# A change to a kernel

A Trainium2 kernel in raw Bass. Each change is traced through the code before it is run; then its result is given, and at the end why.

## The inputs

From the reference program:

~~~python
D_MODEL = 1024
BATCH = 1
SEQ = 256
DEPTH = 1
HG_HEADS = 8
HG_DK = 128
HG_DV = D_MODEL // HG_HEADS
HG_CHUNK = 32
NSA_HEADS = 8
NSA_GROUPS = 2
NSA_REP = NSA_HEADS // NSA_GROUPS
NSA_DK = 128
NSA_DV = 128
CMP_BLOCK = 32
CMP_STRIDE = 16
CMP_HIDDEN = 128
SLC_BLOCK = 64
SLC_TOPK = 16
WINDOW = 512
Q_BLOCK = 64
FORCE_SCORE = 1e4
REL_BUCKETS = 32
REL_MAX_DIST = 128
N_GROUPS = 4
EXP_PER_GROUP = 8
N_EXPERTS = N_GROUPS * EXP_PER_GROUP
TOPK_IN_GROUP = 2
D_EXPERT = D_MODEL // 2
MOE_BLOCK = 128
ALPHA = (2 * DEPTH) ** 0.25
BETA = (8 * DEPTH) ** -0.25
SPLITS = (HG_HEADS * HG_DK, HG_HEADS * HG_DK, HG_HEADS * HG_DV, HG_HEADS * HG_DV,
          NSA_HEADS * NSA_DK,
          NSA_GROUPS * NSA_DK, NSA_GROUPS * NSA_DV,
          NSA_GROUPS * NSA_DK, NSA_GROUPS * NSA_DV,
          NSA_GROUPS * NSA_DK, NSA_GROUPS * NSA_DV,
          3 * NSA_HEADS, D_MODEL, D_MODEL)
D_IN = sum(SPLITS)
N_MEM = 256
HEAD_DIM = 64
ATT_HEADS = 4
CONV_WIDTH = 384
def setup_inputs(seed=0):
    out = dict(first_inputs(seed))
    for name, value in second_inputs(seed + 1).items():
        if name != "x":
            out[name + "_2"] = value
    return out
def setup_inputs(seed=0):
    import zlib
    import numpy as np
    out = dict(_drawn_inputs(seed))
    spreads = {}
    factors = {'b_in': 4.49,
     'hg_lb_logits': 2.859,
     'hg_norm_w': 3.356,
     'cmp_pos_k': 8.0,
     'cmp_w1_k': 3.097,
     'cmp_b1_k': 64.0,
     'cmp_pos_v': 7.038,
     'cmp_b1_v': 8.0,
     'router_grp_b': 8.0,
     'router_exp_b': 3.375,
     'norm_mem_g_2': 8.0,
     'conv_b_2': 25.287,
     'conv_ln_b_2': 51.697,
     'k_k_2': 43.848,
     'lnx_g_2': 13.402,
     'lnx_b_2': 64.0,
     'conv_ln_g_2': 8.0,
     'k_a_2': 2.706,
     'norm_ffn_g_2': 6.839,
     'r_k_2': 2.795}
    for name, (base, spread) in spreads.items():
        noise = np.random.default_rng([zlib.crc32(name.encode()), seed]).standard_normal(out[name].shape)
        drawn = base * np.exp(spread * noise) if base else spread * noise
        out[name] = __import__('jax').numpy.asarray(drawn.astype(out[name].dtype))
    for name, factor in factors.items():
        out[name] = (out[name] * factor).astype(out[name].dtype)
    return out
~~~

## The kernel

This version passes the check below. Parts that the changes do not touch are left out, as marked.

~~~python
from contextlib import ExitStack
import numpy as np
import concourse.bass as bass
from concourse import mybir
F32 = mybir.dt.float32
ALU = mybir.AluOpType
ACT = mybir.ActivationFunctionType
AX = mybir.AxisListType
P = 128
D = 1024
KC = D // P
T = 256
TT = T // P
# ... lines 14 to 17 left out
BANKS = 8
# ... lines 19 to 21 left out
NE1, NE2, CAP = 32, 16, 32
# ... lines 23 to 27 left out
def pack(parts):
    cols, at = {}, 0
    for k, v in parts.items():
        cols[k] = (at, v.shape[1])
        at += v.shape[1]
    return cols, np.concatenate([v.astype(np.float32) for v in parts.values()], 1)
# ... lines 34 to 71 left out
CST, CST_A = constants()
MSK, MSK_A = scan_masks()
UP0 = 4
VA = dict(b=0, mg=52, l0=68, l1=76, hgn=84, nmix=92, nmem=100, nffn=108)
VB = dict(mu0=0, mu1=12, w0=24, a0=30, kk=36, ka=39, rk=42, lxg=45, lxb=48, cb=51, cg=54, cbb=57, b1k=60, b1v=61)
# ... lines 77 to 91 left out
def build(nc, A, out):
    with ExitStack() as ctx:
        def sb(name, n):
            return ctx.enter_context(nc.sbuf_tensor(name, [P, n], F32))
        sems = {}
        def S(name):
            if name not in sems:
                sems[name] = ctx.enter_context(nc.semaphore(name))
            return sems[name]
# ... lines 101 to 103 left out
        hTs = sb("hTs", 2048)
        cst = sb("cst", CST_A.shape[1])
# ... lines 106 to 112 left out
        nffn8 = sb("nffn8", KC)
        ps = ctx.enter_context(nc.psum_tensor("ps", [P, BANKS * 512], F32))
# ... lines 115 to 120 left out
        def v3(ap, b):
            return ap.rearrange("p (b c) -> p b c", b=b)
# ... lines 123 to 126 left out
        def mid(ap, n):
            return ap.unsqueeze(1).to_broadcast([ap.shape[0], n, ap.shape[1]])
        def last(ap, n):
            return ap.unsqueeze(len(ap.shape)).to_broadcast(list(ap.shape) + [n])
# ... lines 131 to 136 left out
        def bank(j, n=512, rows=P):
# ... lines 138 to 188 left out
        def slot(n, shape):
# ... lines 190 to 311 left out
        scoreT = hTs[0:NE2, 0:256]
# ... lines 313 to 321 left out
        XE1 = v3(arena(6)[:, 0:1024], KC)
        YE1, gain1 = arena(6)[:, 1024:1536], arena(6)[:, 1536:2048]
        alpha_eye = hTs[:, 0:128]
        part1, sum1 = hTs[0:64, 512:1024], arena(4)[0:64, 1024:1536]
        sg1, hid1 = hTs[0:CAP1, 1024:1536], hTs[0:CAP1, 1536:2048]
        def ring1(at):
            return at if at < 4 else at - 2
        def tile_at1(at, shape):
# ... lines 330 to 332 left out
            return slot(N1 + ring1(at), shape)
# ... lines 334 to 339 left out
        memn, memT = v3(arena(3), TT), v3(arena(7), KC)
# ... lines 341 to 391 left out
        def dbanks(d):
            return ps[:, 2048 * d:2048 * d + 2048].rearrange("p (b n) -> p b n", b=4)
        def dbank(d, b, o, n):
            return ps[:, 2048 * d + 512 * b + o:2048 * d + 512 * b + o + n]
        def msk(name, d=None, rows=P):
            a, n = MSK[name if d is None else f"{name}{d}"]
            return brow[0:rows, a:a + n]
        xf = v3(arena(0), TT)
        onep, gatep = v3(arena(1)[:, 0:1024], TT), v3(arena(1)[:, 1024:2048], TT)
        XE = v3(hTs[:, 0:1024], KC)
        gateR = v4(arena(4)[:, 1536:1792], TT, 4)
# ... lines 403 to 409 stand in the diff
        up_at += [ring[:, (N2 + m) % RING * TILE:(N2 + m) % RING * TILE + TILE] for m in range(3, 6)]
        up_slots = [v3(a, 4) for a in up_at]
        down_slots = [v3(AR[:, o:o + TILE], 4) for o in (12288, 16384)]
        up_loaded = [S(f"up{k}_loaded") for k in range(4)]
        down_loaded = [S(f"down{k}_loaded") for k in range(2)]
        aff, rank = v3(st[:, 72:104], TT), v3(st[:, 202:234], TT)
        amax, asum = st[:, 104:106], st[:, 106:108]
        affT, work, sel = (hTs[0:NE2, 256 * i:256 * i + 256] for i in range(1, 4))
        top8 = hTs[0:NE2, 1024:1032]
# ... lines 419 to 430 left out
        def _(sp):
            sp.dma_start(x, A["x"].rearrange("(t p) d -> p t d", p=P)).then_inc(S("x_loaded"), 16)
            def plain_tile(n):
# ... lines 434 to 439 left out
                dst = slot(n, shape)
# ... lines 441 to 486 left out
            with sp.Fori(0, NE1 // 4 - 2) as i:
# ... lines 488 to 520 left out
            with sp.Fori(0, (NE2 - 2) // 2) as i:
# ... lines 522 to 530 left out
            for m in range(2):
                sp.wait_ge(S("down2_tiles"), 2 * (NE2 - 2) + m + 1)
                down_tile(NE2 - 1, m)
            for i in range(4):
                sp.wait_ge(S("out_ready"), i + 1)
                c = slice(i % 2 * 512, i % 2 * 512 + 512)
# ... lines 537 to 539 left out
        def _(pool):
            def load(dst, src, name, **how):
                nc.gpsimd.dma_start(dst, src, **how).then_inc(S(name), 16)
            load(cst[:], A["cst"], "constants_loaded")
# ... lines 544 to 565 left out
            load(nffn8[:], A["norm_ffn_g_2"].rearrange("a (p k) -> p (a k)", p=P), "router_bias_loaded")
# ... lines 567 to 584 left out
            for h in range(HEADS):
                if h >= 2:
                    is_full(pool, jU(h - 2, 1))
                for t in range(TT):
                    nc.gpsimd.tensor_tensor(VM[:, h % 2, t], mid(V[:, t, h * P:(h + 1) * P], NC4),
                                            last(C("chunk"), P), ALU.mult).then_inc(S("vm_ready"), 1)
            rsqrt(st[:, 150:166], st[:, 150:166])
            pool.wait_ge(S("heads_normed"), 1)
            for t in range(TT):
                src = bass.AP(relrow.tensor, 255 - P * t, [[2 * T - 1, P], [P * 2 * T, HEADS], [1, T]])
# ... lines 595 to 609 left out
            def gather1(turn, at):
                late = not isinstance(turn, int)
                cols = bass.ds(turn * CAP1 + CAP1 * at, CAP1) if late else slice(CAP1 * at, CAP1 * at + CAP1)
                if late or at > 0:
                    pool.wait_ge(S("turned1"), turn + at)
                for t in range(TT):
                    ins = nc.gpsimd.tensor_copy(gateR[:, t], mid(gatep1[:, t, cols], 4))
                ins.then_inc(S("gate1_ready"), 1)
            fits = is_compact(pool)
            with pool.If(fits > 0):
# ... lines 620 to 622 left out
                with pool.Fori(0, (NE1 - 2) // 2) as i:
# ... lines 624 to 634 left out
            all_out(pool, "cols", 4)
# ... lines 636 to 643 left out
            for i, (o, n) in enumerate(((0, 40), (40, 56))):
                ins = ptt(taps[i], mid(msk("eye32"), n), last(tapc[:, o:o + n], CHUNK), ALU.mult)
# ... lines 646 to 665 left out
            ptt(CV, CV, mid(TMc, 3), ALU.subtract).then_inc(S("conv_centred"), 1)
            pool.wait_ge(S("conv_centred"), 1)
            ptt(CS, CV, CV, ALU.mult).then_inc(S("conv_centred"), 1)
            for p, pair in enumerate(PAIRS):
                for lev, m in enumerate(MERGES):
                    for d, t in pair:
                        mask = mid(msk(f"mergeT{m}_", d), HEADS6)
                        if lev == 0:
# ... lines 674 to 676 left out
                            ptt(b6(XT[d]), b6(XT[d]), mid(msk("eye32"), HEADS6), ALU.add)\
# ... lines 678 to 682 left out
                for d, t in pair:
                    pool.wait_ge(S("prep_ready"), 4 * p + 2 + d + 1)
                    if p:
                        pool.wait_ge(S("rg_out"), 4 * p - 1 + d)
                    ptt(DG[d].rearrange("p c (a n) -> p c a n", a=3),
                        msk("eye64").unsqueeze(1).unsqueeze(1).to_broadcast([P, NC4, 3, 64]),
                        last(decc[d].rearrange("p a c -> p c a"), 64), ALU.mult).then_inc(S("om_out"), 1)
            halves()
# ... lines 691 to 701 stand in the diff
        def _(act):
            act_n = [0]
            def link(ins):
                act_n[0] += 1
                ins.then_inc(S("act_step"), 1)
                act.wait_ge(S("act_step"), act_n[0])
            def ident_bias(dst, src, bias):
                return nc.scalar.activation(dst, src, ACT.Identity, bias=bias)
            act.wait_ge(S("c_loaded"), 16)
            nc.scalar.activation(ccol[:, 0:8], ccol[:, 0:8], ACT.Silu).then_inc(S("c_silu"), 1)
            def parts(j, dst, i):
                is_full(act, j)
                frees(nc.scalar.copy(dst[:, i // 2, (i % 2) * 512:(i % 2) * 512 + 512], bank(j)), j)
            act.wait_ge(S("modc_ready"), 1)
            for j in (0, 2):
                is_full(act, J("hT", j))
                for i in range(2):
                    k = 2 * j + i
                    ins = nc.scalar.activation(hT[:, k, :], v3(bank(J("hT", j)), 2)[:, i, :], ACT.Identity,
                                               bias=modc[:, k:k + 1], scale=modc[:, 8 + k:9 + k])
                frees(ins, J("hT", j))
            for i, r in enumerate(VROWS):
                is_full(act, J("cols", i))
                frees(nc.scalar.copy(colv[:, i * 128:i * 128 + r], bank(J("cols", i), r)), J("cols", i))
            all_out(act, "cols", 4)
            is_full(act, J("rel"))
            frees(nc.scalar.copy(relsb, bank(J("rel"), rows=HEADS)), J("rel"))
# ... lines 729 to 755 left out
            nc.scalar.activation(E[:], B[:], ACT.Exp, scale=-1.0).then_inc(S("exp_ready"), 1)
# ... lines 757 to 761 left out
            for i in range(2):
# ... lines 763 to 765 left out
                frees(nc.scalar.copy(hpart[:, i, :], bank(J("part", i), P)), J("part", i))
# ... lines 767 to 771 left out
            frees(nc.scalar.copy(kcmp, bank(J("kcmp"), 30)), J("kcmp"))
            is_full(act, J("vcmp"))
            frees(nc.scalar.copy(vcmp, v3(bank(J("vcmp"), 256, NBLK), 2)), J("vcmp"))
            for j in range(4):
# ... lines 776 to 778 left out
                for t in range(TT):
                    ins = nc.scalar.copy(KT[:, t, 2 * j * P:(2 * j + 2) * P].rearrange("p (h n) -> p h n", h=2),
                                         v4(bank(J("KT", j)), 2, 2)[:, :, t, :])
                frees(ins, J("KT", j))
            for h in range(HEADS):
# ... lines 784 to 788 left out
                ins = nc.scalar.copy(O[:, :, h, :], v3(bank(jO(h), 256), TT))
# ... lines 790 to 795 left out
            for j in range(4):
                is_full(act, J("OHT", j))
                for i in range(2):
                    ins = nc.scalar.activation(OHT[:, 2 * j + i, :], v3(bank(J("OHT", j)), 2)[:, i, :], ACT.Copy,
                                               scale=col(0, VA["hgn"] + 2 * j + i))
# ... lines 801 to 809 left out
            def carry(h):
                j = jT(h, 0)
                is_full(act, j)
                nc.scalar.copy(arena(1)[:, (h % 2) * 1024:(h % 2) * 1024 + 256], bank(j, 256))
                frees(nc.scalar.copy(arena(1)[0:NBLK, (h % 2) * 1024 + 256:(h % 2) * 1024 + 512],
                                     ps[0:NBLK, (j % BANKS) * 512 + 256:(j % BANKS) * 512 + 512]), j)
                j = jT(h, 1)
                is_full(act, j)
                frees(nc.scalar.copy(arena(1)[:, (h % 2) * 1024 + 512:(h % 2) * 1024 + 1024], bank(j)), j)
                j = jT(h, 2)
                is_full(act, j)
                frees(nc.scalar.copy(ONT[:, h, :], bank(j, 256)), j)
# ... lines 822 to 830 left out
            for j in range(4):
                is_full(act, J("memT", j))
                for i in range(2):
                    ins = nc.scalar.activation(memT[:, 2 * j + i, :], v3(bank(J("memT", j)), 2)[:, i, :], ACT.Copy,
                                               scale=col(0, VA["nmem"] + 2 * j + i))
                frees(ins, J("memT", j))
            for t in range(TT):
                is_full(act, J("vm", t))
                frees(nc.scalar.copy(vm[:, t, :], bank(J("vm", t), 256)), J("vm", t))
# ... lines 840 to 868 left out
            with act.If(fits > 0):
                for b in range(BANKS):
                    act.sem_inc(free[b], 2)
# ... lines 872 to 880 left out
                def turned_out(turn, at):
                    m = at % 2
                    act.wait_ge(S("turned1"), turn + (at + 1))
                    nc.scalar.copy(HT1, ps[:, m * 512:m * 512 + 512]).then_inc(S("hidT1_ready"), 1)
# ... lines 885 to 914 left out
            for j in (0, 2):
                is_full(act, J("h3T", j))
                for i in range(2):
                    ins = nc.scalar.activation(hT[:, 2 * j + i, :], v3(bank(J("h3T", j)), 2)[:, i, :], ACT.Copy,
                                               scale=col(0, VA["nmix"] + 2 * j + i))
                frees(ins, J("h3T", j))
            act.wait_ge(S("pads_ready"), 1)
            for j in range(6):
                is_full(act, J("in2", j))
                frees(nc.scalar.copy(PR[:, 2 * j:2 * j + 2, 1:257], v3(bank(J("in2", j)), 2)), J("in2", j))
# ... lines 925 to 929 left out
            nc.scalar.copy(CA[:, 2, :], b[0][:, 0, :])
# ... lines 931 to 933 left out
            def low_rank(name, dst, func, stack_col):
                for i in range(2):
                    j = J(name, i)
                    is_full(act, j)
                    for c in range(2 * i, min(3, 2 * i + 2)):
                        o = bank(j)[:, (c % 2) * 256:(c % 2) * 256 + 256]
                        if func is None:
                            ins = nc.scalar.copy(dst[:, c, :], o)
# ... lines 942 to 944 left out
            def decays(p, d):
# ... lines 946 to 948 left out
                nc.scalar.activation(KKIN[d], BP[d], ACT.Exp, scale=-DECAY)
                nc.scalar.activation(RIN[d][p], BI[d], ACT.Exp, scale=-DECAY)
                nc.scalar.activation(KIN[d], BI[d], ACT.Exp, scale=DECAY)
                nc.scalar.activation(decc[d], decc[d], ACT.Exp, scale=-DECAY).then_inc(S("decay_exps"), 1)
# ... lines 953 to 963 left out
            for t in range(TT):
                is_full(act, J("vt", t))
                frees(nc.scalar.copy(VTOK[:, t, :], bank(J("vt", t), 384)), J("vt", t))
# ... lines 967 to 969 left out
            frees(nc.scalar.copy(CA[:, 0:2, :], v3(bank(J("ca")), 2)), J("ca"))
            is_full(act, J("qa"))
            frees(nc.scalar.copy(qa, v3(bank(J("qa")), 2)), J("qa"))
            def mexp(h):
                act.wait_ge(S("mem_scores"), h + 1)
                for t in range(TT):
                    ins = nc.scalar.activation(mprob(h)[:, t, :], v3(bank(jM(f"S{h}")), TT)[:, t, :], ACT.Exp,
                                               bias=mmax[:, 2 * h + t:2 * h + t + 1], scale=0.125,
                                               accum_out=msum[:, 2 * h + t:2 * h + t + 1])
                frees(ins, jM(f"S{h}"))
            def mcarry(h):
                is_full(act, jM(f"T{h}"))
                frees(nc.scalar.copy(mprobT(h), v3(bank(jM(f"T{h}")), TT)), jM(f"T{h}"))
            def mout(i):
                is_full(act, jM(f"O{i}"))
                frees(nc.scalar.copy(MIX[:, i, :], bank(jM(f"O{i}"), 256)), jM(f"O{i}"))
# ... lines 986 to 996 left out
            frees(nc.scalar.activation(TMc, bank(jM("CM"), 256), ACT.Copy, scale=1.0 / 384), jM("CM"))
# ... lines 998 to 1001 left out
            frees(nc.scalar.activation(CS[:, 0, :], bank(jM("CR"), 256), ACT.Sqrt, bias=C("eps_conv"),
                                       scale=1.0 / 384), jM("CR"))
            mout(1)
            for p, pair in enumerate(PAIRS):
                for d, t in pair:
                    act.wait_ge(S("tok_full"), 6 * p + 3 * d + 1)
                    nc.scalar.copy(RHS[d][:, :, 0:64], v3(dbank(d, 2, 0, 384), 6)).then_inc(S("tok_out"), 1)
                    for i, (b, dst) in enumerate(((3, PTOK), (0, KTOK))):
                        act.wait_ge(S("tok_full"), 6 * p + 3 * d + i + 2)
                        nc.scalar.copy(dst[d], dbank(d, b, 0, 384)).then_inc(S("tok_out"), 1)
                for d, t in pair:
                    act.wait_ge(S("rhs_full"), 6 * p + d + 1)
                    nc.scalar.copy(RHS[d][:, :, 64:128], v3(dbank(d, 0, 0, 384), 6)).then_inc(S("solve_out"), 1)
                for lev in range(4):
                    for d, t in pair:
                        act.wait_ge(S("lev_full"), 16 * p + 4 * lev + 2 + d + 1)
                        nc.scalar.copy(X[d], dbank(d, 3, 192, 192)).then_inc(S("x_out"), 1)
                for d, t in pair:
                    for i in range(2):
                        act.wait_ge(S("rhs_full"), 6 * p + 2 + 2 * d + i + 1)
                        nc.scalar.activation(WU[d][:, 3 * i:3 * i + 3, :], v3(dbank(d, 1 + i, 0, 384), 3), ACT.Copy,
                                             scale=-1.0).then_inc(S("solve_out"), 1)
# ... lines 1024 to 1026 left out
                for s in range(NC4):
                    n = NC4 * p + s
                    for d, t in pair:
# ... lines 1030 to 1032 left out
                        nc.scalar.copy(HS[d][(n + 1) % 2], v3(dbank(d, chunk_at(d, s), 192, 192), 3))\
                            .then_inc(S("state_out"), 1)
            act.wait_ge(S("conv_normed"), 1)
            for c in range(3):
                ins = nc.scalar.activation(MIX[:, 2 + c, :], CV[:, c, :], ACT.Silu, bias=col(1, VB["cbb"] + c),
                                           scale=col(1, VB["cg"] + c))
            ins.then_inc(S("conv_ready"), 1)
            for i in range(2):
# ... lines 1041 to 1045 left out
                frees(nc.scalar.activation(c3(3072)[:, 2 * i:2 * i + n, :], v3(bank(j, 256 * n), n), ACT.Sqrt,
                                           bias=C("eps_group"), scale=1.0 / 64), j)
            for k in range(0, KC, 2):
                is_full(act, J("h4T", k))
                frees(nc.scalar.activation(hT[:, k, :], bank(J("h4T", k), 256), ACT.Copy,
                                           scale=col(0, VA["nffn"] + k)), J("h4T", k))
            nc.scalar.activation(st[0:1, 236:237], ident[0:1, 0:1], ACT.Exp)
            is_full(act, J("scoreT"))
            frees(nc.scalar.copy(scoreT, bank(J("scoreT"), T, NE2)), J("scoreT"))
            act.wait_ge(S("route_step"), 3)
            nc.scalar.activation(aff, aff, ACT.Exp).then_inc(S("route_exp"), 1)
            is_full(act, J("affT"))
# ... lines 1058 to 1069 stand in the diff
                    act.wait_ge(S("turned2"), i * 4 + (j + 2))
                    nc.scalar.copy(HT2, ps[:, (j % 2) * 512:(j % 2) * 512 + 512]).then_inc(S("hidT_ready"), 1)
                    act.wait_ge(S("down2_tiles"), i * 8 + (2 * j + 2))
                    nc.scalar.copy(YE, ps[:, 1024:1536]).then_inc(S("ye_ready"), 1)
            act.wait_ge(S("sum1_done"), NE2)
            nc.scalar.activation(XE[:], v3(ps[:, 3072:4096], KC), ACT.Square, accum_out=mv[:, 1, 0:1])\
                .then_inc(S("squared"), 1)
        @block.tensor
        def _(pe):
# ... lines 1079 to 1099 left out
            def mm(o, lhsT, rhs, start=True, stop=True):
                return nc.tensor.matmul(o, lhsT, rhs, start=start, stop=stop)
            def chunk_pair(name, i, wt, c0, src):
                products(job(name, i), wt, c0, src)
            def products(j, wt, c0, src, turned=None):
                for c in range(2):
                    for k in range(KC):
                        if turned and c == 0 and k % 2 == 0:
                            is_out(pe, J(turned, k // 2))
                        ins = mm(bank(j)[:, c * 256:c * 256 + 256], wt[:, k, c0 + c * P:c0 + (c + 1) * P],
                                 src[:, k, :], k == 0, k == KC - 1)
                fills(ins, j)
            def token_half(name, i, wt, c0, n, src, t, bias=None, o=None, j=None):
                j = job(name, i) if j is None else j
                o = bank(j, n) if o is None else o
                if bias is not None:
                    mm(o, ones_row, bias, True, False)
                for k in range(KC):
                    ins = mm(o, src[:, k, t * P:(t + 1) * P], wt[:, k, c0:c0 + n], bias is None and k == 0, k == KC - 1)
                return ins, j
            def transposes(name, src, strided=False):
                for j in range(4):
                    b = job(name, j)
                    for c in range(2):
                        for t in range(TT):
                            k = 2 * j + c
                            ins = nc.tensor.transpose(bank(b)[:, c * 256 + t * P:c * 256 + (t + 1) * P],
                                                      src[:, t, k::KC] if strided else src[:, t, k * P:(k + 1) * P], ident)
                    fills(ins, b)
            def half_transposes(name, src, ready, n, strided=False):
                js = [job(name, j) for j in range(n)]
                per = KC // n
                for t in range(TT):
                    pe.wait_ge(S(ready), t + 1)
                    for k in range(KC):
                        o = (k % per) * 256 + t * P
                        ins = nc.tensor.transpose(bank(js[k // per])[:, o:o + P],
                                                  src[:, t, k::KC] if strided else src[:, t, k * P:(k + 1) * P], ident)
# ... lines 1138 to 1141 left out
            def modulation(j, i, c, first, last):
                n = tile("ada")
                for k in range(KC):
                    q = k % 4
                    ins = mm(bank(j)[32 * q:32 * q + 32, :], c[:, k, 7 - i:39 - i], slot(n, (8, 512))[:, k, :],
                             first and k < 4, last and k >= 4)
                return ins
            def mod_rows(name, i0):
                for i in range(2):
                    j = job(name, i)
                    fills(mm(bank(j), C("fold")[:, i0 + i:i0 + i + 1].to_broadcast([P, P]), mod2), j)
# ... lines 1153 to 1161 left out
            for k in range(4):
                ins = mm(bank(j)[:, 4 * k:4 * k + 4], mod1[:, k * P:(k + 1) * P], C("fold")[:, 0:4])
            fills(ins, j)
            pe.wait_ge(S("vectors_loaded"), 16 * N_VEC)
            for i, r in enumerate(VROWS):
                j = job("cols", i)
# ... lines 1168 to 1170 left out
            fills(mm(bank(j, rows=HEADS), rel, onehot), j)
            all_out(pe, "hT", 4)
            for name in ("q", "f"):
                for i in range(2):
                    n = tile(name)
                    for c in range(2):
                        chunk_pair(name, 2 * i + c, slot(n, (8, 512)), 256 * c, hT)
            for name in ("v", "g"):
                for i in range(2):
                    n = tile(name)
                    for t in range(TT):
                        ins, j = token_half(name, 2 * i + t, slot(n, (8, 512)), 0, 512, hT, t)
                        fills(ins, j)
            for i in range(2):
                n = tile("nq")
                for c in range(2):
                    chunk_pair("nq", 2 * i + c, slot(n, (8, 512)), 256 * c, hT)
            n = tile("kvc")
            for c in range(2):
                chunk_pair("kvc", c, slot(n, (8, 512)), 256 * c, hT)
            for s in "sw":
                n = tile("kv" + s)
                chunk_pair("k" + s, 0, slot(n, (8, 512)), 0, hT)
                for t in range(TT):
                    ins, j = token_half("v" + s, t, slot(n, (8, 512)), 256, 256, hT, t)
# ... lines 1196 to 1198 left out
            for t in range(TT):
                ins, _ = token_half("gate", 0, slot(n, (8, 24)), 0, 24, hT, t, brow_at(n)[1][:, 0:24],
                                    bank(j)[:, 24 * t:24 * t + 24], j)
            fills(ins, j)
            for i in range(2):
# ... lines 1204 to 1206 left out
                for p in range(32):
                    q = p % 4
                    ins = mm(bank(j, P)[32 * q:32 * q + 32, :], blocks[i][:, 30 * p:30 * p + 32],
                             slot(n, (32, 128))[:, p, :], p < 4, p >= 28)
                fills(ins, j)
            for i in range(2):
                is_out(pe, J("part", i))
                j = job("hid", i)
                fills(mm(bank(j, 30), hpart[:, i, :], C("fold")), j)
# ... lines 1216 to 1396 left out
            with pe.If(fits > 0):
                for b in range(BANKS):
                    pe.sem_inc(full[b], 2)
# ... lines 1400 to 1483 left out
            def gather(g):
                cols = slice(0, P) if isinstance(g, int) else bass.ds(g * P, P)
# ... lines 1486 to 1512 left out
            def all_experts():
# ... lines 1514 to 1525 left out
                pe.sem_inc(S("first_done"), NE1)
# ... lines 1527 to 1670 left out
            def merge_first(p, d, lev):
                pe.wait_ge(S("om_out"), lev * 2 + (14 * p + 4 + d + 1))
                pe.wait_ge(S("x_out"), lev * 2 + (10 * p + d + 1))
                pe.sem_inc(S("level_begun"), 1)
# ... lines 1675 to 1679 left out
            def merge_second(p, d, lev):
                pe.wait_ge(S("lev_out"), lev * 4 + (16 * p + d + 1))
                pe.sem_inc(S("level_begun"), 1)
# ... lines 1683 to 1687 left out
            def solved(p, d):
# ... lines 1689 to 1691 left out
                for i in range(2):
                    for h in range(3 * i, 3 * i + 3):
                        for c in range(NC4):
                            tc = slice(32 * c, 32 * c + 32)
# ... lines 1696 to 1700 left out
            def reads(p, d):
                pe.wait_ge(S("solve_out"), 6 * p + 2 + 2 * d + 2)
                for h in range(HEADS6):
                    for c in range(NC4):
                        tc = slice(32 * c, 32 * c + 32)
                        ins = product(lane(d, c, h, 192, 32), WU[d][tc, h, 0:64], block32(PR_[d], c, unit(h)))
                ins.then_inc(S("qg_full"), 1)
            def decayed(p, d):
                pe.wait_ge(S("rg_out"), 4 * p + d + 1)
                for h in range(HEADS6):
                    for c in range(NC4):
                        tc = slice(32 * c, 32 * c + 32)
                        ins = product(lane(d, c, h, 0, 64), WU[d][tc, h, 0:64], PTOK[d][tc, 64 * h:64 * h + 64])
                ins.then_inc(S("qg_full"), 1)
            def additions(p, d, t):
                pe.wait_ge(S("rg_out"), 4 * p + 2 + d + 1)
                for i in range(2):
                    for h in range(HEADS6):
                        for c in range(NC4):
                            tc, hc = slice(32 * c, 32 * c + 32), slice(64 * h, 64 * h + 64)
                            a, b = (PTOK[d][tc, hc], WU[d][tc, h, 64:128]) if i == 0 else                                 (KTOK[d][tc, hc], VTOK[tc, t, hc])
                            ins = product(lane(d, c, h, 192, 64), a, b, i == 0 and h < 2)
                for i in range(2):
                    for h in range(HEADS6):
                        for c in range(NC4):
                            tc, hc = slice(32 * c, 32 * c + 32), slice(64 * h, 64 * h + 64)
# ... lines 1727 to 1730 left out
            def advance(p, d, s):
# ... lines 1732 to 1736 left out
                for h in range(HEADS6):
                    r, pc = slice(64 * (h % 2), 64 * (h % 2) + 64), h // 2
# ... lines 1739 to 1741 left out
                if n < 2 * NC4 - 1:
                    for h in range(HEADS6):
                        r, pc = slice(64 * (h % 2), 64 * (h % 2) + 64), h // 2
                        ins = product(lane(d, c, h, 192, 64), GB[d][r, c, 64 * pc:64 * pc + 64], H[r, pc, :], False)
                    ins.then_inc(S("step_full"), 1)
            for p, pair in enumerate(PAIRS):
# ... lines 1748 to 1756 left out
                with pe.Fori(0, 4) as lev:
# ... lines 1758 to 1776 left out
            def project(k0, k1):
                for n, js in outs:
                    for t, j in enumerate(js):
                        for k in range(k0, k1):
                            ins = mm(bank(j), MIX[:, k, t * P:(t + 1) * P], slot(n, (8, 512))[:, k, :], k == 0, k == 7)
# ... lines 1782 to 1789 left out
            for t in range(TT):
                for n, js in outs:
                    for k in range(5, KC):
                        ins = mm(bank(js[t]), MIX[:, k, t * P:(t + 1) * P], slot(n, (8, 512))[:, k, :], False, k == 7)
                    fills(ins, js[t])
            half_transposes("h4T", xf, "xf_ready", 8)
            n = tile("router2")
            logits("scoreT", "h4T", slot(n, (8, 16)), 16, 1)
            is_out(pe, J("scoreT"))
            j = job("aff")
            for t in range(TT):
                ins = nc.tensor.transpose(bank(j)[:, 16 * t:16 * t + 16], scoreT[:, t * P:(t + 1) * P],
                                          ident[0:NE2, 0:NE2])
# ... lines 1803 to 1805 left out
            for t in range(TT):
                ins = nc.tensor.transpose(bank(j, rows=NE2)[:, t * P:(t + 1) * P], aff[:, t, :], ident)
            fills(ins, j)
            assert J("affT") % BANKS < 4 and J("rankT") % BANKS < 4
            for b in range(4, 8):
                is_out(pe, max(q for q in range(turn[0]) if q % BANKS == b))
            for b in range(4, 8):
                nc.tensor.matmul(ps[:, b * 512:b * 512 + 512], ident, x[:, (b - 4) // 2, b % 2 * 512:b % 2 * 512 + 512],
                                 start=True, stop=True, skip_group_check=True)
            pe.wait_ge(S("place_ready"), 2)
            j = job("rankT")
# ... lines 1817 to 1836 stand in the diff
                        for g in range(2):
                            k = 4 * (m % 2) + 2 * half + g
                            pe.wait_ge(up_loaded[k // 2], i * 64 + (32 * (m // 2 + 1) + (16 if k < 2 else 0)))
                            wt.append(up_slots[k])
                        for k in range(4):
                            for q in range(4):
                                ins = mm(u[32 * q:32 * q + 32, :], XE[:, 4 * half + k, 32 * m:32 * m + 32],
                                         wt[q // 2][:, k, (q % 2) * 512:(q % 2) * 512 + 512],
# ... lines 1845 to 1847 left out
                    pe.wait_ge(S("gate_ready"), i * 4 + (m + 1))
                    for t in range(TT):
                        nc.tensor.transpose(u[:, 256 + t * P:256 + (t + 1) * P], gateR2[:, t].rearrange("p a n -> p (a n)"),
# ... lines 1851 to 1853 left out
                    ins.then_inc(S("turned2"), 1)
                    pe.wait_ge(S("hidT_ready"), i * 4 + (m + 1))
                    for part in range(2):
                        pe.wait_ge(down_loaded[part], i * 64 + (16 * (m + 1) + (16 if part == 0 else 0)))
                        for k in range(2):
                            for q in range(4):
                                half, f = q // 2, 2 * (q % 2) + k
                                ins = mm(ps[32 * q:32 * q + 32, 1024:1536],
# ... lines 1862 to 1866 left out
                    for t in range(TT):
                        for half in range(2):
                            b, r = 4 + 2 * t + half, slice(64 * half, 64 * half + 64)
                            ins = nc.tensor.matmul(ps[:, b * 512:b * 512 + 512], HT2[r, 256 + t * P:256 + (t + 1) * P],
                                                   YE[r, :], start=False, stop=True, skip_group_check=True)
                        ins.then_inc(S(f"sum{t}_done"), 1)
        @block.vector
        def _(dve):
# ... lines 1875 to 1888 left out
            cp = nc.vector.tensor_copy
# ... lines 1890 to 1918 left out
            def mod_columns(j, dst, shift, scale):
                is_full(dve, j)
                cp(dst[0], shift)
                ins = ts(dst[1], scale, 1.0, None, ALU.add)
                frees(ins, j)
                is_out(dve, j)
                dve.sem_inc(S("modc_ready"), 1)
            def sliding(dst, name):
                link(nc.vector.memset(dst, 0.0))
                say(cp(dst[:, :, 7], ccol[:, 0:8]), name)
# ... lines 1929 to 1949 left out
            all_out(dve, "cols", 4)
# ... lines 1951 to 1957 left out
            def rows_added(name, i, dst, row):
# ... lines 1959 to 1962 left out
                for t in range(TT):
# ... lines 1964 to 1967 left out
                    dve.sem_inc(S("bias_added"), 1)
# ... lines 1969 to 1977 left out
            for i in range(2):
                nc.vector.memset(blocks[i][:, 960:962], 0.0)
                for g in range(2):
                    src = kvc[:, 2 * i + g, :]
                    src = bass.AP(src.tensor, src.offset, [src.ap[0], [1, 32], [16, NBLK]])
                    ins = tt(v4(blocks[i][:, 0:960], 32, 2)[:, :, g, :], src, last(colv[:, 384 + 32 * i:416 + 32 * i], NBLK), ALU.add)
# ... lines 1984 to 1998 left out
            for h in range(HEADS):
# ... lines 2000 to 2002 left out
                for t in range(TT):
# ... lines 2004 to 2018 left out
                    if t == 1:
                        dve.sem_inc(free[j % BANKS], 1)
# ... lines 2021 to 2200 left out
            with dve.If(fits > 0):
# ... lines 2202 to 2207 left out
                def hidden1(turn, at):
                    u = ps[:, (at % 2) * 512:(at % 2) * 512 + 512]
                    dve.wait_ge(S("up_full"), turn * 4 + 4 * (at + 1))
                    cp(part1, u[64:128]).then_inc(S("part_ready"), 1)
# ... lines 2212 to 2215 left out
                def gained(turn, at):
                    dve.wait_ge(S("down1_full"), turn + (at + 1))
                    tt(YE1, ps[:, 1024:1536], gain1, ALU.mult).then_inc(S("ye1_out"), 1)
# ... lines 2219 to 2316 left out
            for i in range(2):
# ... lines 2318 to 2322 left out
                dve.sem_inc(S("kk_sums"), 1)
            def prepare(p, d, part):
# ... lines 2325 to 2357 left out
                else:
                    for a, b in ((PEND[d], PIN[d]), (KEND[d], KIN[d])):
                        ins = tt(a.rearrange("p a (c n) -> p (a c) n", c=NC4), b.rearrange("p a (c n) -> p (a c) n", c=NC4),
                                 last(decc[d].rearrange("p a c -> p (a c)"), CHUNK), ALU.mult)
# ... lines 2362 to 2387 left out
            def masked(dst, d, banks, o, name):
                a = dbanks(d)[:, banks, o:o + 96].rearrange("p b (a n) -> p b a n", a=3)
                m = msk(name, d).unsqueeze(1).unsqueeze(1).to_broadcast([P, 2, 3, CHUNK])
# ... lines 2391 to 2395 left out
            for p, pair in enumerate(PAIRS):
                for d, t in pair:
                    dve.wait_ge(S("prod_full"), 4 * p + d + 1)
                    masked(ATM, d, slice(1, 3), 0, "strictT").then_inc(S("prod_out"), 1)
                for d, t in pair:
                    dve.wait_ge(S("prod_full"), 4 * p + 2 + d + 1)
                    masked(BT, d, slice(0, 4, 3), 0, "strictT").then_inc(S("prod_out"), 1)
                    masked(KR, d, slice(0, 4, 3), 96, "uptoT").then_inc(S("prod_out"), 1)
# ... lines 2404 to 2406 left out
                for d, t in pair:
                    masked(PR_, d, slice(1, 3), 96, "uptoT").then_inc(S("prod_out"), 1)
                for lev in range(4):
                    for d, t in pair:
                        dve.wait_ge(S("lev_full"), 16 * p + 4 * lev + d + 1)
                        tt(b6(PONE[d]), b6(dbank(d, 3, 0, 192)), mid(msk("eye32"), HEADS6), ALU.add)\
# ... lines 2413 to 2429 left out
                else:
# ... lines 2431 to 2437 left out
                    say(tt(CV, CV, mid(CS[:, 0, :], 3), ALU.mult), "conv_normed")
                for d, t in pair:
# ... lines 2440 to 2443 left out
                    if p == 0:
                        ins = cp(y, in_banks(d, 384))
# ... lines 2446 to 2449 left out
            dve.sem_inc(S("y_done"), 1)
# ... lines 2451 to 2465 left out
            def second_residual(t):
                for i in range(2):
                    j = J("y2", 2 * i + t)
                    is_full(dve, j)
                    c = slice(512 * i, 512 * i + 512)
                    carried(tt(x[:, t, c], x[:, t, c], bank(j), ALU.add), j)
            rms_norm(xf, x, "xf_ready", second_residual)
            for k in range(1, KC, 2):
# ... lines 2474 to 2477 left out
            carried(cp(aff, v3(bank(j, 32), TT)), j)
            link(nc.vector.tensor_reduce(amax, aff, AX.X, ALU.max))
            say(tt(aff, aff, last(amax, NE2), ALU.subtract), "route_step")
# ... lines 2481 to 2483 left out
            say(tt(aff, aff, last(asum, NE2), ALU.mult), "aff_ready")
            is_out(dve, J("affT"))
            for r in range(CAP // 8):
                link(nc.vector.max(out=top8, in_=work))
                link(nc.vector.match_replace(out=work, in_to_replace=top8, in_values=work, imm_value=-1.0))
            link(ts(work, work, 0.0, None, ALU.is_lt))
            link(ts(affT, work, 0.0, 1.0, ALU.mult, ALU.add))
            link(nc.vector.tensor_tensor_scan(sel, affT, work, 0.0, ALU.mult, ALU.add))
            link(tt(sel, sel, work, ALU.mult))
            say(ts(sel, sel, -1.0, None, ALU.add), "place_ready")
# ... lines 2494 to 2499 stand in the diff
            dve.wait_ge(S("router_bias_loaded"), 48)
            for t in range(TT):
# ... lines 2502 to 2510 stand in the diff
            half_stats(v3(ps[:, 2048:4096], TT), 0)
            link(stt(rstd[:, 0:1], mv[:, 0, 0:1], mv[:, 0, 0:1], mv[:, 0, 1:2], ALU.mult, ALU.add))
            say(ts(rstd[:, 0:1], rstd[:, 0:1], 1e-6, None, ALU.add), "variance_ready")
            dve.wait_ge(S("squared"), 4)
            say(ts(rstd[:, 1:2], mv[:, 1, 0:1], 1.0 / 1024, 1e-6, ALU.mult, ALU.add), "variance_ready")
            dve.wait_ge(S("fg_loaded"), 32)
            for t in range(TT):
                dve.wait_ge(S("rstd_ready"), roots_asked() - 1 + t)
                for half in range(2):
                    b, c = 4 + 2 * t + half, slice(half * 512, half * 512 + 512)
                    stt(x[:, t, c], ps[:, b * 512:b * 512 + 512], rstd[:, t:t + 1], fg[half], ALU.mult, ALU.mult)\
# ... lines 2522 to 2533 left out
def kernel(**inputs):
# ... lines 2535 to 2540 left out
    fixed = {"cst": CST_A, "masks": MSK_A, "causal": causal(), "onehot": buckets()}
# ... lines 2542 to 2551 left out
~~~

## The check

Each version is built for the chip and then run in the instruction-level simulator with its race detector on. The run must end, and the outputs must be finite and agree with the reference within bounds. A version can fail by a data race, a semaphore race, a deadlock, NaN or inf, wrong values, a read of memory that it has not written, or a refusal by the build. The simulator fills memory that was never written with NaN and refuses most reads of bytes that still belong to an earlier tile.

## Change 1, to the kernel above

~~~diff
--- before.py
+++ after.py
@@ -403,7 +403,8 @@
         HT1 = arena(4)[:, 0:512]
         HT2, hid2 = vv[:, 0:512], vv[0:64, 512:1024]
         gateR2 = v4(cst[:, 128:384], TT, 4)
-        YE = hTs[:, 1024:1536]
+        YE, rows2 = hTs[:, 1024:1536], hTs[:, 1536:2048]
+        onehot2 = v3(cst[:, 384:448], TT)
         fg = (colv[:, 0:512], brow[:, 1024:1536])
         up_at = [ring[:, (N2 + m) % RING * TILE:(N2 + m) % RING * TILE + TILE] for m in range(3)]
         up_at += [AR[:, 8192:12288], AR[:, 4096:8192]]
@@ -691,11 +692,17 @@
             all_out(pool, "h4T", 8)
             load(fg[0], A["final_norm_g_2"][0, 0:512].partition_broadcast(P), "fg_loaded")
             pool.wait_ge(S("onehot_ready"), 2)
-            with pool.Fori(0, NE2 // 4) as i:
-                for j in range(4):
-                    pool.wait_ge(S("turned2"), i * 4 + (j + 1))
+            pool.wait_ge(S("turned2"), 1)
+            for t in range(TT):
+                ins = nc.gpsimd.tensor_copy(gateR2[:, t], mid(gatep[:, t, 0:CAP], 4))
+            ins.then_inc(S("gate_ready"), 1)
+            with pool.Fori(0, (NE2 - 1) // 3) as i:
+                for j in range(1, 4):
+                    cols = bass.ds(i * 96 + CAP * j, CAP)
+                    pool.wait_ge(S("turned2"), i * 3 + (j + 1))
+                    nc.gpsimd.tensor_copy(onehot2, onep[:, :, cols]).then_inc(S("onehot2_ready"), 1)
                     for t in range(TT):
-                        ins = nc.gpsimd.tensor_copy(gateR2[:, t], mid(gatep[:, t, bass.ds(i * 128 + 32 * j, 32)], 4))
+                        ins = nc.gpsimd.tensor_copy(gateR2[:, t], mid(gatep[:, t, cols], 4))
                     ins.then_inc(S("gate_ready"), 1)
             halves()
         @block.scalar
@@ -1058,12 +1065,9 @@
             frees(nc.scalar.copy(work, bank(J("affT"), T, NE2)), J("affT"))
             act.wait_ge(S("router_bias_loaded"), 48)
             with act.Fori(0, NE2 // 4) as i:
-                act.wait_ge(S("xe_full"), i + 1)
-                for k in range(4):
-                    ins = nc.scalar.activation(XE[:, k, :], ps[:, 1024 + 128 * k:1152 + 128 * k], ACT.Copy,
-                                               scale=nffn8[:, k:k + 1])
-                ins.then_inc(S("xe_ready"), 1)
                 for j in range(4):
+                    act.wait_ge(S("picked2"), i * 4 + (j + 1))
+                    nc.scalar.copy(rows2, ps[:, 1536:2048]).then_inc(S("rows2_out"), 1)
                     act.wait_ge(S("up2_tiles"), i * 8 + (2 * j + 2 + UP0))
                     nc.scalar.activation(hid2, ps[0:64, (j % 2) * 512:(j % 2) * 512 + 512], ACT.Silu)\
                         .then_inc(S("silu2_ready"), 1)
@@ -1817,20 +1821,27 @@
             for t in range(TT):
                 ins = nc.tensor.transpose(bank(j)[:, 16 * t:16 * t + 16], sel[:, t * P:(t + 1) * P], ident[0:NE2, 0:NE2])
             fills(ins, j)
-            pe.wait_ge(S("onehot_ready"), 1)
             for b in range(BANKS):
                 is_out(pe, max(q for q in range(turn[0]) if q % BANKS == b))
             pe.sem_inc(S("up2_tiles"), UP0)
             pe.sem_inc(S("turned2"), 1)
             with pe.Fori(0, NE2 // 4) as i:
-                for k in range(KC):
-                    for t in range(TT):
-                        ins = mm(ps[:, 1024 + 128 * k:1152 + 128 * k], xf[:, t, k::KC],
-                                 onep[:, t, bass.ds(i * 128, 128)], t == 0, t == TT - 1)
-                ins.then_inc(S("xe_full"), 1)
                 for m in range(4):
-                    if m == 0:
-                        pe.wait_ge(S("xe_ready"), i * 2 + 2)
+                    pe.wait_ge(S("onehot2_ready"), i * 4 + (m + 1))
+                    for half in range(2):
+                        for t in range(TT):
+                            q = 2 * half + t
+                            ins = mm(ps[32 * q:32 * q + 32, 1536:2048], onehot2[:, t],
+                                     xf[:, t, 512 * half:512 * half + 512])
+                    ins.then_inc(S("picked2"), 1)
+                    pe.wait_ge(S("rows2_out"), i * 4 + (m + 1))
+                    pe.sem_inc(S("level_begun"), 1)
+                    for k in range(KC):
+                        for half in range(2):
+                            r = slice(64 * half, 64 * half + 64)
+                            ins = mm(ps[r, 1536 + CAP * k:1536 + CAP * k + CAP], rows2[r, k::KC], msk("eye32")[r])
+                    ins.then_inc(S("xe_full"), 1)
+                    pe.wait_ge(S("xe_ready"), i * 4 + (m + 1))
                     u = ps[:, (m % 2) * 512:(m % 2) * 512 + 512]
                     for half in range(2):
                         wt = []
@@ -2494,6 +2505,7 @@
             j = J("rankT")
             is_full(dve, j)
             carried(cp(rank, v3(bank(j, 32), TT)), j)
+            tt(onehot2, last(rank[:, :, 0], CAP), mid(msk("slot"), TT), ALU.is_equal).then_inc(S("onehot2_ready"), 1)
             for t in range(TT):
                 ins = tt(v3(onep[:, t, :], NE2), last(rank[:, t, :], CAP), mid(msk("slot"), NE2), ALU.is_equal)
             say(ins, "onehot_ready")
@@ -2502,9 +2514,9 @@
                 ins = tt(v3(gatep[:, t, :], NE2), v3(onep[:, t, :], NE2), last(aff[:, t, :], CAP), ALU.mult)
             say(ins, "onehot_ready")
             with dve.Fori(0, NE2 // 4) as i:
-                dve.wait_ge(S("xe_full"), i + 1)
-                tt(XE[:, 4:8, :], v3(ps[:, 1536:2048], 4), last(nffn8[:, 4:8], P), ALU.mult).then_inc(S("xe_ready"), 1)
                 for j in range(4):
+                    dve.wait_ge(S("xe_full"), i * 4 + (j + 1))
+                    tt(XE[:, :, CAP * j:CAP * j + CAP], v3(ps[:, 1536:1792], KC), last(nffn8[:], CAP), ALU.mult)                        .then_inc(S("xe_ready"), 1)
                     dve.wait_ge(S("silu2_ready"), i * 4 + (j + 1))
                     tt(hid2, hid2, ps[64:128, (j % 2) * 512:(j % 2) * 512 + 512], ALU.mult).then_inc(S("hid2_ready"), 1)
             dve.wait_ge(S("sum0_done"), NE2)
~~~

### Trace

1. Hunks in order.
- Names: `rows2` = hTs[:, 1536:2048]; `onehot2` = cst[:, 384:448] as [128, 2, 32].
- Pool: expert 0's gate copy is peeled. The loop becomes 5 trips of j = 1..3, and each step also copies a slice of `onep` into `onehot2` (new semaphore `onehot2_ready`).
- Act: the XE half-copy is removed. A copy of bank 3 into `rows2` is added (`picked2` waited, `rows2_out` incremented).
- PE: the wait on `onehot_ready` and the gather per four experts are removed. Each expert now gets four picking products into bank 3, then sixteen products against `eye32` back into bank 3, with `xe_full` and `xe_ready` counted per expert.
- DVE: `onehot2` for expert 0 is written before `onep`. One XE multiply per expert replaces the old one per group.

2. Arithmetic of the picks. For q = 2*half + t, the product is `onehot2[:, t]` [128, 32] transposed times `xf[:, t, 512*half:...]` [128, 512], written to partitions 32q..32q+31 and columns 1536:2048. That is one full bank of 512 fp32. Rows 0-63 hold t = 0 and 1 of the lower half of the model dimension, and rows 64-127 those of the upper half. Is the missing accumulation over t a fault? The second product contracts 64 rows with `msk("eye32")[r]`. The use `ptt(b6(XT[d]), b6(XT[d]), mid(msk("eye32"), HEADS6), ALU.add)` over 128 rows is consistent with a mask that is one where column = p mod 32; the mask's own definition is left out. Each output column n then sums row n of both t blocks, which replaces the accumulation.

3. Does the feature order match? The old partition p held feature 8p+k, from `xf[:, t, k::KC]`. Now `rows2[r, k::KC]` gives 64 columns, so partition 64*half+j gets feature 512*half+8j+k = 8(64*half+j)+k. It is the same layout, and it matches `nffn8`, loaded as "a (p k) -> p (a k)". For k = 7 the output is columns 1760:1792. DVE reads `v3(ps[:, 1536:1792], KC)` as [128, 8, 32], against XE[:, :, 32j:32j+32] and `last(nffn8[:], CAP)`, all [128, 8, 32]. Shapes agree.

4. PSUM flags. Every new product uses the default start=True, stop=True, with nothing accumulating. Each `eye32` product clears the bits of bank 3 over its two quadrants; by the Trainium skill's PSUM page only bits are cleared, and data outside the written bytes stays. No open group sits in bank 3: the sums are in banks 4-7, down in bank 2, up in banks 0 and 1. No partial sum is lost.

5. Do row tiles 0 and 64 collide in bank 3? The `eye32` products alternate K rows 0-63 into partitions 0-63 and rows 64-127 into partitions 64-127. The PSUM page quotes a vendor warning against different row tiles in one bank, and measures the collision per bank × 32-partition quadrant. These two write quadrants 0-1 and 2-3, which are disjoint. The measured form does not arise, though the quoted warning is broader. Picks use all 128 rows, hence a single row tile.

6. Bank 3 handoffs for expert e. PE's picks end in `picked2`, value e+1. Act waits `i * 4 + (j + 1)` = e+1, copies, and increments `rows2_out`. PE waits for that, then overwrites bank 3. The last `eye32` product raises `xe_full` to e+1; DVE waits for it, reads, and raises `xe_ready`. PE waits e+1 before the up products, hence before the picks of e+1. The skill says matmuls complete in program order, so one increment on the last product covers those before it. Before expert 0, `is_out` runs over every bank.

7. `rows2` reuse. Act's copy for e+1 waits for `picked2` = e+2, which follows the `eye32` products of e on PE. First write: columns 1536:2048 held the end of hT, apparently; scoreT was written over hT's start after the score product, and the picks come much later on PE. `work`, `sel` and `top8` end at column 1032. YE ends at 1536. All 128 rows of `rows2` are written before being read.

8. `onehot2` counts. DVE's first write gives 1, and PE's expert 0 waits for 1. Pool at i = 0, j = 1 waits for `turned2` 2: the seed `pe.sem_inc(S("turned2"), 1)` plus expert 0's transposes. It writes columns 32:64 and raises to 2. Middle: i = 2, j = 2 is expert 8, columns 192+64 = 256, wait 9, value 9. Last: i = 4, j = 3 is expert 15, columns 384+96 = 480:512, wait 16, value 16. PE's last wait is 3*4+4 = 16. `turned2` ≥ e+1 follows the picks of e-1 on PE, so the overwrite is ordered. DVE's first write precedes `onehot_ready` 2, which pool awaits.
`gate_ready` is 1 from the peeled copy and e+1 after, as PE's unchanged `i * 4 + (m + 1)` asks.

9. Does the removed PE wait on `onehot_ready` expose a read? PE no longer reads `onep`; pool does, after `pool.wait_ge(S("onehot_ready"), 2)`. `rank[:, :, 0]` is [128, 2], broadcast to [128, 2, 32] against `mid(msk("slot"), TT)`. `rank` was copied under `carried`, ahead of the `onep` product that already read it. Closed.

10. Can the engines wait in a circle? PE expert e needs `onehot2` (pool, after the turn of e-1), `rows2_out` (Act, after YE of e-1, whose `down2_tiles` are on PE before the picks of e), and `xe_ready` (DVE, after `hid2` of e-1, which PE needed to turn e-1). Every edge points to work earlier in the expert order. No cycle.

11. XE. DVE writes slice j of a group after `xe_full` of that expert; PE last read that slice four experts earlier. `sel` and `affT` under XE were read by PE transposes before the first `xe_full`. Act's final Square waits for `sum1_done` 16.

12. `level_begun` gains 16 increments on PE. The printed lines show increments and no wait; any wait among left-out lines would belong to the scan, ahead of this loop. Nothing printed is disturbed.

13. Operand legality. Pool's new copy is SBUF to SBUF. Products with K = 64 at base partition 64 have both operands starting there. DVE's multiply has one PSUM input. An output at partition 96 with 32 rows has the shape of `u[32 * q:32 * q + 32, :]`.

14. Is cst[:, 384:448] free, and does `eye32` survive? The layouts of `constants()` and `scan_masks()` are left out, as are `halves()` and the load of `fg[1]` into brow[:, 1024:1536]. A constant read by pool's last `halves()` within 384:448, or `eye32` at or above column 1024, would break values or race. The printed lines after the router show no `C(...)` read, and DVE's final scale uses immediates. No fault is shown.

15. Weighing. Counts, shapes, feature order and bank handoffs all close. The riskiest new access is the second use of bank 3 within one expert, closed by `pe.wait_ge(S("rows2_out"), i * 4 + (m + 1))` and the `xe_ready` wait. What remains is the unseen layout of the cst and brow columns, which would show as wrong values or a race. The forecast is a pass.

Verdict before the run: it passes the check (chance of passing: 77 in 100).

### Result

The version passed the check.

## Why change 1 passed

A near version failed with a data race:

~~~text
PsumBankConflict: PSUM bank conflict (core 0): DVE READ(ps) and the earlier Activation READ(ps) both use PSUM bank 3, partitions 0-31, and nothing orders them: the earlier instruction is Activation instruction #456 and engine DVE is only synchronized with Activation instructions through #455.
Prior Instruction I-1592 : ACT TensorCopy wait:S[picked2]>=R[Activation_tmp_1589] out=[dt.float32@hTs_set+1536:[[2048, 128], [1, 256]]] in=[dt.float32@ps_set+1536:[[4096, 128], [1, 256]]]  update:S[rows2_out]++1
[cut]
~~~

From that version to this one:

~~~diff
--- before.py
+++ after.py
@@ -1068,5 +1068,5 @@
                 for j in range(4):
                     act.wait_ge(S("picked2"), i * 4 + (j + 1))
-                    nc.scalar.copy(rows2[:, 0:256], ps[:, 1536:1792]).then_inc(S("rows2_out"), 1)
+                    nc.scalar.copy(rows2, ps[:, 1536:2048]).then_inc(S("rows2_out"), 1)
                     act.wait_ge(S("up2_tiles"), i * 8 + (2 * j + 2 + UP0))
                     nc.scalar.activation(hid2, ps[0:64, (j % 2) * 512:(j % 2) * 512 + 512], ACT.Silu)\
@@ -1835,5 +1835,5 @@
                                      xf[:, t, 512 * half:512 * half + 512])
                     ins.then_inc(S("picked2"), 1)
-                    pe.wait_ge(S("rows2_out"), i * 8 + (2 * m + 2))
+                    pe.wait_ge(S("rows2_out"), i * 4 + (m + 1))
                     pe.sem_inc(S("level_begun"), 1)
                     for k in range(KC):
@@ -2516,6 +2516,4 @@
             with dve.Fori(0, NE2 // 4) as i:
                 for j in range(4):
-                    dve.wait_ge(S("picked2"), i * 4 + (j + 1))
-                    cp(rows2[:, 256:512], ps[:, 1792:2048]).then_inc(S("rows2_out"), 1)
                     dve.wait_ge(S("xe_full"), i * 4 + (j + 1))
                     tt(XE[:, :, CAP * j:CAP * j + CAP], v3(ps[:, 1536:1792], KC), last(nffn8[:], CAP), ALU.mult)                        .then_inc(S("xe_ready"), 1)
~~~

The change is safest to doubt at PSUM bank 3. Within one expert PE fills it, Act copies it, PE refills it and DVE reads it. What keeps this right is that Act alone takes the picked rows: `nc.scalar.copy(rows2, ps[:, 1536:2048]).then_inc(S("rows2_out"), 1)`. PE waits for `rows2_out` before the `eye32` products, and DVE reads only after `xe_full`. So the DVE read lies behind the Act read of the same expert. `xe_ready` then holds back the next picks, and so Act's next copy.

The near version split the copy: Act took columns 1536:1792 and DVE took 1792:2048, each waiting only on `picked2`. The message names the Act copy by its `in=` range and a DVE read of bank 3. The DVE instruction is not in the printed part; it is likely `cp(rows2[:, 256:512], ps[:, 1792:2048])`, since the other DVE read waits for `xe_full`, after both copies.

The columns are disjoint and both accesses are reads. The deciding rule, in the message and on the Trainium skill's PSUM page, goes by bank and quadrant and counts read against read. The page measures that pairing as `PSUM_COLLISION` on trn2. This pass is a simulator result; a chip is not run.

The trace in hindsight. The forecast was right. Step 6 decided it: it follows Act's copy, `rows2_out`, the refill, `xe_full` and DVE's read in one chain, and step 15 names that second use of bank 3 as the riskiest.

Step 11 is false in "`sel` and `affT` under XE were read by PE transposes". The router's printed PE transposes read `scoreT`, `aff` and `sel`; the printed reader of `affT` is DVE's own `tensor_tensor_scan`.

Step 8 is wrong in "It writes columns 32:64": in `nc.gpsimd.tensor_copy(onehot2, onep[:, :, cols])` those columns slice the source, and all of `onehot2` is written. Its counts stand. Step 14's "DVE's final scale uses immediates" fits only the variance lines; the last product takes `rstd[:, t:t+1]` and `fg[half]`, though still no `C(...)`.

Step 7 guesses at what hTs[:, 1536:2048] held ("apparently"). Steps 2 and 14 rest on left-out mask and constant layouts, and step 12 on unseen waits. The pass settles for the simulator that these do no harm there, and that step 5's two row tiles draw no report; the chip is not run.

To carry over. When a PSUM evacuation is split or merged between ScalarE and VectorE, check that accesses by the two engines to one bank and quadrant are ordered by a semaphore, even when both read and their columns are disjoint.
